# A change to a kernel

A Trainium2 kernel in raw Bass. Each change is traced through the code before it is run; then its result is given, and at the end why.

## The inputs

From the reference program:

~~~python
D_MODEL = 1024
BATCH = 1
SEQ = 256
DEPTH = 2
PLE_DIM = 256
DIFF_HEADS = 8
DIFF_HEAD_DIM = 64
DIFF_V_DIM = 2 * DIFF_HEAD_DIM
MLA_HEADS = 8
MLA_Q_RANK = 384
MLA_KV_RANK = 256
MLA_NOPE_DIM = 64
MLA_ROPE_DIM = 32
MLA_V_DIM = 64
ROPE_THETA = 10000.0
REL_BUCKETS = 32
REL_MAX_DIST = 128
DENSE_FF = 2816
N_EXPERTS = 8
TOP_K = 2
EXPERT_FF = 3584
EXPERT_BLOCK = 128
Q_BLOCK = 128
EPS = 1e-5
DEEPNORM_ALPHA = (2.0 * DEPTH) ** 0.25
DEEPNORM_BETA = (8.0 * DEPTH) ** -0.25
N_DENSE = (DEPTH + 1) // 2
N_MOE = DEPTH // 2
DIFF_Q_COLS = DIFF_HEADS * 2 * DIFF_HEAD_DIM
DIFF_K_COLS = DIFF_HEADS * 2 * DIFF_HEAD_DIM
DIFF_V_COLS = DIFF_HEADS * DIFF_V_DIM
GATE_COLS = 2 * D_MODEL
IN_SIZES = (DIFF_Q_COLS, DIFF_K_COLS, DIFF_V_COLS, MLA_Q_RANK, MLA_KV_RANK, MLA_ROPE_DIM, GATE_COLS)
IN_SPLIT_IDX = [sum(IN_SIZES[:j + 1]) for j in range(len(IN_SIZES) - 1)]
IN_COLS = sum(IN_SIZES)
GRID_W = 64
EPS_2 = 1e-6
A_HEADS = 8
A_KV_HEADS = 2
A_HEAD_DIM = 64
A_BLOCK = 128
def setup_inputs(seed=0):
    out = dict(first_inputs(seed))
    for name, value in second_inputs(seed + 1).items():
        if name != "x":
            out[name + "_2"] = value
    return out
def setup_inputs(seed=0):
    import zlib
    import numpy as np
    out = dict(_drawn_inputs(seed))
    spreads = {}
    factors = {'b_gate': 4.847,
     'diff_subln_g': 3.43,
     'mla_q_norm_g': 4.995,
     'mla_kv_norm_g': 7.088,
     'q_norm_g_2': 8.0,
     'k_norm_g_2': 8.0}
    for name, (base, spread) in spreads.items():
        noise = np.random.default_rng([zlib.crc32(name.encode()), seed]).standard_normal(out[name].shape)
        drawn = base * np.exp(spread * noise) if base else spread * noise
        out[name] = jnp.asarray(drawn.astype(out[name].dtype))
    for name, factor in factors.items():
        out[name] = (out[name] * factor).astype(out[name].dtype)
    return out
~~~

## The kernel

This version passes the check below. Parts that the changes do not touch are left out, as marked.

~~~python
import math
from contextlib import ExitStack
from dataclasses import dataclass
import concourse.bass as bass
from concourse import mybir
from concourse.alu_op_type import AluOpType as ALU
F32 = mybir.dt.float32
F32R = mybir.dt.float32r
I32 = mybir.dt.int32
I16 = mybir.dt.int16
ACT = mybir.ActivationFunctionType
AX = mybir.AxisListType
# ... lines 13 to 18 left out
SLOTS = 96
# ... lines 20 to 42 left out
class Counts:
    def __init__(self, new):
        self.new, self.sems, self.n, self.known, self.found = new, {}, {}, None, {}
    def up(self, name, *keys, by=1):
        if name not in self.sems:
            self.sems[name] = self.new(name)
        self.n[name] = self.n.get(name, 0) + by
        for key in keys:
            self.found[key] = (self.sems[name], self.n[name])
        return self.sems[name], by
    def at(self, *key):
        if self.known is None:
            return None, 0
        return self.known[key]
# ... lines 57 to 236 left out
        self.units, self.unit, self.end, self.whole, self.before = [], {}, [], [], []
# ... lines 238 to 365 left out
        for ex in range(8):
# ... lines 367 to 429 left out
            o += [("t0",) + k for k in K]
            for k in range(1, 6):
                scan = step == 1 and k < 3
                o += [("lq", k) + c for c in K]
                if scan:
                    o += [("s1", l, 0, k - 1)]
                if k in (3, 4):
                    o += [("kd",) + K[k - 3]]
                if k == 5:
                    o += [("dr",) + c for c in K]
                o += [("lu", k) + c for c in K]
                if scan:
                    o += [("s2", l, 0, k - 1)]
                if step == 1 and k == 3:
                    o += [("zn", l)]
            o += fill[1:2] + [("zsig", l)] if step == 0 else []
            o += [("du", l, step)]
            if step == 0:
                o += [("M0", l, 1, d) for d in range(2)]
        for n in range(2):
            o += [("s1", l, 1, n), ("s2", l, 1, n)]
        o += [("dend", l), fill[2], ("odT", l)] + fill[3:]
    def ffn2(self, l):
        a, m, o = self.a, self.m, self.order
        o += [("rms", f"f2{l}"), ("fstart", l)]
        xt = [("xT", f"f2{l}", 1)]
        for cb in range(6):
            for k in range(2):
                o += self.gemm(("up", l, cb, k), "ffn2", m.xT, a["w_up_2"][l], "b", 8, 2816 * k + 512 * cb,
                               min(512, 2816 - 512 * cb), xt)
        self.gemms["up", l, 0, 0].fresh = f"f2{l}"
        need = [("hT2", l, c) for c in range(6)]
        dn = [self.gemm(("dn", l, cb), "ffn2", m.hT2, a["w_down_2"][l], "a", 22, 512 * cb, 512, need) for cb in range(2)]
        o += dn[0][0:1] + [("fend", l)] + dn[0][1:2] + [("flast", l)] + dn[0][2:] + dn[1]
        if l == 1:
            o += [("out", "out")]
class Engine:
    def __init__(self, k, e):
        self.e, self.p, self.m, self.a, self.c = e, k.plan, k.m, k.a, k.counts
        self.at = k.counts.at
        self.prev, self.next_unit, self.tiles = None, 0, 2
        self.last_held = self.p.last
    def up(self, name, *keys):
        sem, by = self.c.up(name, *keys)
        self.prev = (sem, self.c.n[name])
        return sem, by
    def first_inverse(self, K):
        _, step, d = K
        return self.m.A[d][d] if step else self.m.kd[d]
    def spread(self, t, d):
        return self.m.R[d][:, 4:8, :].rearrange("p a b -> p (a b)") if t else self.m.kd[d]
    def psum(self, *key):
        return self.m.ps[self.p.slot[key]]
    def run(self):
        order, j = self.p.order, 0
        while j < len(order):
            if order[j][0] == "begin":
                n = j
                while order[n][0] != "finish":
                    n += 1
                self.experts(j + 1, n)
                j = n
            else:
                self.step(j)
            j += 1
    def step(self, j):
        self.j = j
        n = min(self.p.end[j] + AHEAD, len(self.p.units))
        if j <= self.last_held:
            n = min(n, self.p.next_block)
        self.ahead(n)
        self.do(self.p.order[j])
    def more(self):
        self.ahead(min(self.p.end[self.j] + 1 + AHEAD, len(self.p.units)))
    def ahead(self, n):
        while self.next_unit < n:
            self.weights(self.next_unit)
            self.next_unit += 1
    def weights(self, u):
        pass
# ... lines 510 to 516 stand in the diff
        self.restore(state)
        self.c.n = n
        with self.e.Else():
            self.tiles = 1
            for j in range(j0, j1):
                self.step(j)
    def state(self):
        return self.prev, self.next_unit
    def restore(self, state):
        self.prev, self.next_unit = state
class Tensor(Engine):
    def __init__(self, k, e):
        super().__init__(k, e)
        self.n, self.open, self.free, self.opened = 0, set(), [(), (), (), ()], None
        self.used = [0, 0, 0, 0]
    def state(self):
        return super().state(), self.n, set(self.open), list(self.free), list(self.used)
    def restore(self, state):
        super().restore(state[0])
        self.n, self.open, self.free, self.used = state[1], set(state[2]), list(state[3]), list(state[4])
# ... lines 537 to 543 stand in the diff
        few, self.prev = self.prev, None
        least = {k: v for k, v in self.c.n.items()}
        self.restore(state)
        self.c.n = n
        with self.e.Else():
            self.tiles = 2
            for j in range(j0, j1):
                self.step(j)
        self.prev = few
        self.c.n.update(least)
    def fill(self, key, *free):
        s = min((s for s in range(4) if s not in self.open), key=lambda s: self.used[s])
        self.touch(s)
        for f in self.free[s]:
            self.e.wait_ge(*self.at(*f))
        self.free[s] = free
        self.p.slot[key] = s
        return self.m.ps[s]
    def touch(self, s):
        self.n += 1
        self.used[s] = self.n
    def close(self, *key):
        s = self.p.slot[key]
        self.open.discard(s)
        self.touch(s)
    def do(self, step):
        what, a = step[0], step[1:]
        if what == "u":
            self.unit(*a)
        elif what == "embed":
            self.e.wait_ge(*self.at("ld", "ident"))
            for t in range(2):
                self.normed("x0", t)
        elif what == "tables":
            ps = self.fill(("step",), ("dt",))
            self.e.wait_ge(*self.at("ld", "tb"))
            self.e.wait_ge(*self.at("ld", "step"))
            self.e.matmul(ps[:, 0:8], self.m.step[:, :], self.m.tb[:, :], start=True, stop=True) \
                .then_inc(*self.up("mm_table", ("full", "step")))
        elif what == "far":
            self.distances(*a)
        elif what == "bias":
            self.bias(*a)
        elif what == "cT":
            self.e.wait_ge(*self.at("lnorm", a[0], 1))
            self.turned("mla", self.m.cq, ("cqT", a[0]), 0, 3)
            self.turned("mla", self.m.ck, ("ckT", a[0]), 0, 2)
        elif what == "qTm":
            self.e.wait_ge(*self.at("rope", a[0]))
            q4 = self.m.qr[:, :, :].rearrange("p t (h n) -> p t h n", h=8)
            for nm, src in (("q", q4), ("k", self.m.kk)):
                for h0 in (0, 4):
                    self.heads("mla", src, ("hT" + nm, a[0], h0), h0, 4, 96)
        elif what == "ms":
            self.mla_scores(*a)
        elif what == "mt":
            self.turn_scores("mla", self.m.sm_, ("mt",) + a, ("mexp",) + a, a[1] % 2, 3)
        elif what == "mp":
            self.mla_values(*a)
        elif what == "dstart":
            self.e.wait_ge(*self.at("ob", a[0], 3))
            self.turned("diff", self.m.ob, ("obT", a[0]), 0, 4)
        elif what == "ds":
            self.diff_scores(*a)
        elif what == "dt":
            self.diff_turn(*a)
        elif what == "dp":
            self.diff_values(*a)
        elif what == "oaT":
            self.e.wait_ge(*self.at("dnorm", a[0]))
            self.turned("merge", self.m.oa, ("oaT",) + a, a[1], 4)
        elif what == "mT":
            self.e.wait_ge(*self.at("m", *a))
            self.turned("merge", self.m.m, ("mT",) + a, 4 * a[1], 4)
        elif what == "ln" or what == "rms":
            for t in range(1 if a[0] in self.p.split else 2):
                self.normed(a[0], t)
        elif what == "second":
            self.normed(a[0], 1)
        elif what == "pT":
# ... lines 624 to 694 left out
    def unit(self, g, j):
# ... lines 696 to 740 left out
        else:
            tiles = range(2)
            if early:
# ... lines 744 to 753 left out
                tiles = ()
            for t in tiles:
# ... lines 756 to 906 left out
    def counts(self):
        self.e.wait_ge(*self.at("cnt"))
        self.most = self.e.value_load(self.m.cnt[0:1, 0:1], min_val=0, max_val=256)
# ... lines 910 to 920 left out
    def whole(self, g, j):
        e, m, G, u = self.e, self.m, self.p.gemms[g], self.p.unit[g, j]
        ex, pair, last = g[1], g[0] == "e13", j == len(G.units) - 1
# ... lines 924 to 934 left out
        if self.tiles == 1:
# ... lines 936 to 990 left out
    def lift(self, ex):
# ... lines 992 to 994 left out
        n = SLOTS if self.tiles == 1 else 128
# ... lines 996 to 999 left out
    def upper(self, ex):
        e, m = self.e, self.m
        ps = self.fill(("xu", ex))
        if self.tiles == 1:
# ... lines 1004 to 1024 left out
    def across(self, ex, cb):
# ... lines 1026 to 1028 left out
        if self.tiles == 1:
# ... lines 1030 to 1037 left out
    def scatter(self, q):
# ... lines 1039 to 1048 left out
        for c in range(2):
            out = ps[:, 512 * c:512 * c + 512]
            if self.tiles == 2:
# ... lines 1052 to 1297 left out
class Scalar(Engine):
# ... lines 1299 to 1318 left out
    def do(self, step):
# ... lines 1320 to 1389 left out
        elif what == "counts":
            e.wait_ge(*self.at("cnt"))
            self.most = e.value_load(m.cnt[0:1, 0:1], min_val=0, max_val=256)
        elif what == "lift":
            e.wait_ge(*self.at("full", "xe", a[0], 0))
            n = SLOTS if self.tiles == 1 else 128
            e.activation(m.xe[:, 0:4, 0:n], bands(self.psum("xe", a[0]), 8)[:, 0:4, 0:n], ACT.Copy) \
                .then_inc(*self.up("a_moe", ("xe", a[0], 0)))
        elif what == "upper" and self.tiles == 2:
# ... lines 1399 to 1407 left out
        elif what == "across":
            ex, cb = a
            e.wait_ge(*self.at("full", "ac", ex, cb))
            if self.tiles == 1:
# ... lines 1412 to 1460 left out
            e.wait_ge(*self.at("full", "odT", *a))
            for y, b, q in MIXED:
                e.activation(blocks_of(m.obT3[0])[:, :, q], mixed(self.psum("odT", *a))[:, :, y, b], ACT.Copy) \
                    .then_inc(*self.up("hi_merge2", ("hiT", "odT", y) + a))
        elif what == "mdT":
            self.high("merge2", ("mdT",) + a, bands(self.psum("mdT", *a), 4), m.mT2[0][:, 4 * a[1]:4 * a[1] + 4, :])
        elif what == "fend":
            self.convolved(a[0], 5, 0)
        elif what == "flast":
            self.convolved(a[0], 5, 1)
    def gate_of_expert(self, g, ps):
        e, m, ex, cb = self.e, self.m, g[1], g[2]
        if cb > 1:
            e.wait_ge(*self.at("full", "ac", ex, cb - 2))
        elif ex:
            e.wait_ge(*self.at("full", "ac", ex - 1, 6 - cb))
        if self.tiles == 1:
            e.wait_ge(*self.at("full", *g))
            e.activation(m.hb[:, cb % 2, 0, 0:384].rearrange("p (i n) -> p i n", i=3),
                         ps[:, 0:768].rearrange("p (i c n) -> p i c n", i=3, c=2)[:, :, 0, :], ACT.Silu) \
                .then_inc(*self.up("a_moe", ("hbs", ex, cb)))
            return
        e.wait_ge(*self.at("full", "low", *g))
        e.activation(m.hb[:, cb % 2, 0, :], ps[:, 0:512], ACT.Silu).then_inc(*self.c.up("a_low", ("hbslow", ex, cb)))
        e.wait_ge(*self.at("full", *g))
        e.activation(m.hb[:, cb % 2, 1, :], ps[:, 0:512], ACT.Silu).then_inc(*self.up("a_moe", ("hbs", ex, cb)))
    def product(self, g, G):
        e, m, nm = self.e, self.m, g[0]
        if nm in ("bo", "bd", "wo", "w2", "w3", "oat", "od", "wo2", "dn"):
            if nm == "w3":
                cb, n = g[1], G.w // 128
                e.wait_ge(*self.at("ev", "w3", cb))
                e.activation(m.hT[0][:, 4 * cb:4 * cb + n, :],
                             m.tmp[:, 0:2 * G.w].rearrange("p (k n) -> p k n", n=256), ACT.Copy) \
                    .then_inc(*self.up("hi_ffn", ("hiT", "hT", cb)))
            return
        ps = self.psum(*g)
        if nm == "g":
            return
        if nm == "e13":
            self.gate_of_expert(g, ps)
            return
        e.wait_ge(*self.at("full", *g))
        if nm in ("q", "k"):
            dst = m.qT if nm == "q" else m.kT
            e.activation(dst[:, 4 * g[2]:4 * g[2] + 4, :], bands(ps, 4), ACT.Copy).then_inc(*self.up("a_qkv", ("ev",) + g))
        elif nm == "v":
            e.activation(m.v[:, :, 512 * g[2]:512 * g[2] + 512], bands(ps), ACT.Copy) \
                .then_inc(*self.up("a_qkv", ("ev",) + g))
        elif nm in ("cq", "ck"):
            dst = m.cq if nm == "cq" else m.ck
            e.activation(dst[:, :, :], bands(ps)[:, :, 0:G.w], ACT.Copy).then_inc(*self.up("a_latent", ("ev",) + g))
        elif nm == "uq":
            e.activation(m.qr[:, :, G.n0:G.n0 + G.w], bands(ps)[:, :, 0:G.w], ACT.Copy) \
                .then_inc(*self.up("a_latent", ("ev",) + g))
        elif nm == "ukv":
            cb = g[2]
            for t in range(2):
                pv = ps[:, t * 512:t * 512 + 512].rearrange("p (h n) -> p h n", h=4)
                e.activation(m.kk[:, t, 4 * cb:4 * cb + 4, 0:64], pv[:, :, 0:64], ACT.Copy)
                ins = e.activation(m.vm[:, t, 4 * cb:4 * cb + 4, :], pv[:, :, 64:128], ACT.Copy)
            ins.then_inc(*self.up("a_latent", ("ev",) + g))
        elif nm == "w1":
            if g[1]:
                e.wait_ge(*self.at("ev", "w3", g[1] - 1))
            e.activation(m.sgm[:, 0:2 * G.w], ps[:, 0:2 * G.w], ACT.Sigmoid).then_inc(*self.up("a_ffn", ("sgm", g[1])))
        elif nm == "pp":
            gP = m.gP if g[1] == 0 else m.gP1
            e.activation(gP[:, :, g[2], :], bands(ps), ACT.Copy).then_inc(*self.up("a_ple", ("ev",) + g))
        elif nm == "pg":
            if g[2]:
                e.wait_ge(*self.at("py", g[1], 0))
            e.activation(m.gE[:, :, :], bands(ps), ACT.Sigmoid).then_inc(*self.up("a_ple", ("ev",) + g))
        elif nm == "pr":
            c, o = g[1], 8 if g[1] == 0 else 0
            if c == 0:
                e.activation(m.lgt[:, :, :], bands(ps)[:, :, 0:8], ACT.Copy).then_inc(*self.up("a_route", ("logits",)))
            else:
                e.wait_ge(*self.at("py", 1, c - 1))
            e.activation(m.gE1[:, :, o:THIRD], bands(ps)[:, :, o:THIRD], ACT.Sigmoid).then_inc(*self.up("a_ple", ("ev",) + g))
        elif nm == "e2":
            ex = g[1]
            if ex:
                e.wait_ge(*self.at("stored", ex - 1))
            if self.tiles == 1 and ex == 7:
                ins = e.activation(m.yb[:, 0, 0:512], ps[:, 0:512], ACT.Copy)
            elif self.tiles == 1:
                ins = e.activation(m.yb[:, 0, 0:768], ps[:, 0:768], ACT.Copy)
            else:
                ins = e.activation(m.yb[:, 0, :], ps[:, :], ACT.Copy)
                if ex < 7:
                    ins = e.activation(m.yb[:, 1, :], self.psum("e2u", ex)[:, :], ACT.Copy)
            ins.then_inc(*self.up("a_moe", ("ev",) + g))
            if ex < 7:
                rows = self.a["yd"][256 * ex:256 * ex + 256, :]
                e.wait_ge(*self.prev)
                e.wait_ge(*self.at("ld", "blank", ex))
                if self.tiles == 1:
                    e.dma_start(rows[0:96, 0:768], m.yb[0:96, 0, 0:768]).then_inc(*self.c.up("stored", by=16))
                    e.dma_start(rows[0:96, 768:1024].rearrange("(i p) n -> p i n", p=32),
                                m.yb[96:128, 0, 0:768].rearrange("p (i n) -> p i n", i=3)) \
                        .then_inc(*self.c.up("stored", ("stored", ex), by=16))
                else:
                    for t in range(2):
                        for c in range(2):
                            cols = rows[128 * t:128 * t + 128, :].rearrange("r (i c n) -> r c i n", i=4, c=2)[:, c]
                            e.dma_start(cols, m.yb[:, t, 512 * c:512 * c + 512].rearrange("p (i n) -> p i n", i=4)) \
                                .then_inc(*self.c.up("stored", ("stored", ex), by=16))
        elif nm == "dc":
            if g[2] == 2:
                e.wait_ge(*self.at("tap", g[1], 0))
            e.activation(m.cin[g[2] % 2][:, :, 2:258], bands(ps, 4), ACT.Copy).then_inc(*self.up("a_conv", ("ev",) + g))
        elif nm == "zb":
            zr, k = m.odn[:, :, :, :].rearrange("p t h n -> p t (h n)"), g[2]
            if k == 0:
                e.activation(m.bd[:, :, :], bands(ps)[:, :, 0:32], ACT.Copy).then_inc(*self.up("a_beta", ("bdv", g[1])))
            to, of = (slice(240, 512), slice(0, 272)) if k else (slice(0, 240), slice(32, 272))
            for r, t, y in ROWS:
                ins = e.activation(zr[r, y, to], bands(ps)[r, t, of], ACT.Copy)
            ins.then_inc(*self.up("a_conv", ("ev",) + g))
        elif nm == "gm":
            e.activation(m.gm[:, (g[2] + 2) % 4], bands(ps), ACT.Sigmoid).then_inc(*self.up("a_gate2", ("ev",) + g))
        elif nm == "qa":
            e.activation(m.qk[:, :, 0:8, :], ps[:, :].rearrange("p (t h n) -> p t h n", t=2, n=64), ACT.Copy) \
                .then_inc(*self.up("a_grid", ("ev",) + g))
        elif nm == "ka":
            pv = ps[:, :].rearrange("p (t h n) -> p t h n", t=2, n=64)
            e.activation(m.qk[:, :, 8:10, :], pv[:, :, 0:2, :], ACT.Copy)
            e.activation(m.va[:, :, :, :], pv[:, :, 2:4, :], ACT.Copy).then_inc(*self.up("a_grid", ("ev",) + g))
        elif nm == "up":
            _, l, cb, k = g
            n = G.w // 128
            if (cb, k) == (0, 0):
                e.wait_ge(*self.at("ld", "cwf", l))
                e.wait_ge(*self.at("fzero", l))
            if cb:
                self.convolved(l, cb - 1, k)
                e.wait_ge(*self.at("ftap", l, cb - 1, k))
            e.activation(m.ci[k][:, 0:n, 1:257], ps[:, 0:2 * G.w].rearrange("p (c n) -> p c n", c=n), ACT.Copy) \
                .then_inc(*self.up("a_ffn2", ("ev",) + g))
            e.wait_ge(*self.prev)
            if cb > 1:
                e.wait_ge(*(self.at("hT2", l, cb - 2) if k else self.at("fm", l, cb - 2)))
            for c in range(n):
                wc = m.cwf[:, 22 * k + 4 * cb + c, 0:1]
                ins = e.activation(m.co[cb % 2][k][:, c, :], m.ci[k][:, c, 0:256], ACT.Copy, scale=wc)
            ins.then_inc(*self.up("a_ffn2", ("tap0", l, cb, k)))
    def convolved(self, l, cb, k):
        e, m, co = self.e, self.m, self.m.co[cb % 2]
        n = min(512, 2816 - 512 * cb) // 128
        if k == 0:
            e.wait_ge(*self.at("ftap", l, cb, 0))
            if cb:
                e.wait_ge(*self.at("fm", l, cb - 1))
            e.activation(m.sgf[:, 0:n, :], co[0][:, 0:n, :], ACT.Sigmoid).then_inc(*self.up("a_ffn2", ("fsg", l, cb)))
        else:
            e.wait_ge(*self.at("fm", l, cb))
            e.activation(m.hT2[0][:, 4 * cb:4 * cb + n, :], co[1][:, 0:n, :], ACT.Copy) \
                .then_inc(*self.up("hi_ffn2", ("hiT", "hT2", l, cb)))
    def beta(self, l, k):
        e, m = self.e, self.m
        if k == 0:
            e.wait_ge(*self.at("ld", "al1", l))
            e.wait_ge(*self.at("ld", "al0", l))
            e.activation(m.al[:, 0, :], m.al[:, 0, :], ACT.Exp)
            e.wait_ge(*self.at("sp0", l))
            e.activation(m.sp[:, :, :], m.sp[:, :, :], ACT.Exp).then_inc(*self.up("a_beta", ("sp1", l)))
        elif k == 1:
            e.wait_ge(*self.at("sp2", l))
            e.activation(m.sp[:, :, :], m.sp[:, :, :], ACT.Ln).then_inc(*self.up("a_beta", ("sp3", l)))
        else:
            e.wait_ge(*self.at("dl", l))
            e.activation(m.bd[:, :, 0:16], m.bd[:, :, 0:16], ACT.Sigmoid).then_inc(*self.up("a_beta", ("beta", l)))
    def heads(self, stage, key, dst, h0, hc, dk):
        self.e.wait_ge(*self.at("full", *key))
        self.e.activation(dst[:, h0:h0 + hc, :],
                          self.psum(*key)[0:dk, 0:hc * 256].rearrange("p (h n) -> p h n", h=hc), ACT.Copy) \
            .then_inc(*self.up("a_" + stage, key))
    def soft(self, stage, s, mx, sm, b, parts, ready, key, src=None):
        src = s[:, b] if src is None else src
        self.e.wait_ge(*self.at(*ready))
        for j in range(2):
            for q, o, n in parts:
                c = 2 * j + q
                ins = self.e.activation(s[:, b, j, o:o + n], src[:, j, o:o + n], ACT.Exp, bias=mx[:, b, c:c + 1],
                                        accum_out=sm[:, b, c:c + 1])
        ins.then_inc(*self.up("a_" + stage, key))
    def layernorm(self, tag):
        self.root(("ln", tag, 0))
        if tag != "f1":
            self.tile_high(tag, 0)
# ... lines 1652 to 1741 left out
class Vector(Engine):
# ... lines 1743 to 1764 left out
    def do(self, step):
# ... lines 1766 to 1843 left out
        elif what == "index":
            ex = a[0]
            if ex:
                for h in range(2 if ex == 1 else self.tiles):
# ... lines 1848 to 1852 left out
        elif what == "lift":
# ... lines 1854 to 1856 left out
            n = SLOTS if self.tiles == 1 else 128
# ... lines 1858 to 2187 left out
    def product(self, g, G):
# ... lines 2189 to 2194 left out
        if nm == "e2":
            e.wait_ge(*self.at("full", *g))
            if self.tiles == 1:
# ... lines 2198 to 2262 left out
        elif nm == "e13":
            ex, cb = g[1:]
            if self.tiles == 1:
# ... lines 2266 to 2373 left out
    def experts(self, j0, j1):
        self.e.wait_ge(*self.at("cnt"))
        self.most = self.e.value_load(self.m.cnt[0:1, 0:1], min_val=0, max_val=256)
# ... lines 2377 to 2569 left out
        before = (l, step, 0) if n else (l, 0, 1)
# ... lines 2571 to 2637 left out
class Pool(Engine):
# ... lines 2639 to 2646 left out
    def experts(self, j0, j1):
        self.e.wait_ge(*self.at("cnt"))
        self.most = self.e.value_load(self.m.cnt[0:1, 0:1], min_val=0, max_val=256)
        super().experts(j0, j1)
    def load(self, key, dst, src):
        n = len(self.landed)
        if n >= NLOAD:
            self.e.wait_ge(*self.landed[n - NLOAD])
        name = f"load{n % NLOAD}"
        self.e.dma_start(dst, src).then_inc(*self.c.up(name, ("ld",) + key, by=16))
        self.landed.append((self.c.sems[name], self.c.n[name]))
    def rows(self, key, dst, src, n):
        self.load(key, dst, src.broadcast_to([128, n]))
    def run(self):
        m, a = self.m, self.a
        self.load(("pq",), m.pq[:, :], a["positions_q"])
        self.load(("pk",), m.pk[:, :], a["positions"].partition_broadcast(128).rearrange("p a n -> p (a n)"))
        self.load(("tb",), m.tb[:, :], a["rel_bias_table"])
        self.load(("step",), m.step[:, :], a["c_step"])
        self.load(("own",), m.own[:, :], a["c_own"])
        self.rows(("invf",), m.invf[:, :], a["c_invf"], 16)
        self.load(("cmask",), m.cmask[:, :], a["c_cmask"])
        super().run()
    def do(self, step):
        e, m, w, what, a = self.e, self.m, self.a, step[0], step[1:]
        if what == "angles":
            e.wait_ge(*self.at("cos"))
            self.latent_rows(0)
        elif what == "lnorm":
            i = a[0]
            if i:
                e.wait_ge(*self.at("lam", 0))
            for k, nm in enumerate(("lambda_q1", "lambda_k1", "lambda_q2", "lambda_k2")):
                self.rows(("lq", i, k), m.lq[:, k, :], w[nm][i:i + 1, :], 64)
        elif what == "dstart":
            i = a[0]
            e.wait_ge(*self.at("ob", i, 3))
            self.rows(("sg", i), m.sg[:, :], w["diff_subln_g"][i:i + 1, :], 128)
            for cb in range(4):
                for t in range(2):
                    self.rows(("g", i, cb, t), m.g[:, cb, t, :], w["b_gate"][i:i + 1, 512 * cb:512 * cb + 512], 512)
        elif what == "oaT" and a[1] == 0:
            i = a[0]
            e.wait_ge(*self.at("dnorm", i))
            e.wait_ge(*self.at("ev", "bo", i, 1))
            self.rows(("lg", i), m.lg[:, :], w["ln_mix_g"][i:i + 1, :], 1024)
            self.rows(("lb", i), m.lb[:, :], w["ln_mix_b"][i:i + 1, :], 1024)
        elif what == "mT" and a[1] == 1:
            i = a[0]
            e.wait_ge(*self.at("full", "mT", i, 1))
            self.load(("pf", i), (m.pf if i == 0 else m.pf1)[:, :, :], w["p"][i].rearrange("a (t p) d -> p (a t) d", p=128))
            if i == 0:
                self.rows(("fg", 0), m.fg[:, :], w["ln_ffn_g"][0:1, :], 1024)
                self.rows(("fb", 0), m.fb[:, :], w["ln_ffn_b"][0:1, :], 1024)
                for ex in range(8):
                    blank = w["yd"][256 * ex:256 * ex + 256, :].rearrange("(p s) n -> p (s n)", p=128)
                    self.load(("blank", ex), blank, w["c_blank"])
            else:
                self.rows(("rv",), m.rv[:, :], w["c_rev"], 8)
                self.load(("tri",), m.tri[:, :, :], w["c_tri"])
                self.rows(("iota",), m.iota[:, :], w["c_iota"], 256)
                self.load(("tok",), m.tokf[:, :, :], w["c_tok"])
        elif what == "ln" and a[0] == "f0":
            e.wait_ge(*self.at("ln", "f0", 1))
            self.latent_rows(1)
        elif what == "rows":
            for t in range(2):
                e.wait_ge(*self.at("ln", "m1", t))
                self.load(("xd", t), w["xd"][128 * t:128 * t + 128, :], m.x[:, t, :])
        elif what == "index":
            ex = a[0]
            e.wait_ge(*self.at("idx", ex))
            if ex == 0:
                for t in range(2):
                    e.wait_ge(*self.at("ld", "xd", t))
            else:
                e.wait_ge(*self.at("full", "e13", ex - 1, 0))
            if ex and self.tiles == 1:
                self.taken("xg0", ("xg", ex, 0), m.xg[0:SLOTS, 0, :], w["xd"], m.idx[0:SLOTS, 0:1])
                return
            for h in range(2):
                self.taken(f"xg{h}", ("xg", ex, h), m.xg[:, h, :], w["xd"], m.idx[:, h:h + 1])
        elif what == "fetch":
            t = a[0]
            if t:
                e.wait_ge(*self.at("combined", 0))
            else:
                e.wait_ge(*self.at("row"))
                e.wait_ge(*self.at("ld", "blank", 7))
                e.wait_ge(*self.at("stored", 6))
            for s in range(2):
                self.taken(f"yg{s}", ("yg", t, s), m.yg[:, s, :], w["yd"], m.row[:, s, t:t + 1])
        elif what == "gains":
            e.wait_ge(*self.at("full", "e13", 7, 0))
            for h in range(self.tiles):
                e.wait_ge(*self.at("xg", 7, h))
            self.rows(("fg", 1), m.fg1[:, :], w["ln_ffn_g"][1:2, :], 1024)
            self.rows(("fb", 1), m.fb1[:, :], w["ln_ffn_b"][1:2, :], 1024)
        elif what == "rms" and a[0] == "n0":
            e.wait_ge(*self.at("full", "e2", 7))
            self.rows(("gn", "n0"), m.gn[:, :], w["norm_mix_g_2"][0:1, :], 1024)
            for u in (self.p.next_block, self.p.next_block + 1):
                _, _, kc, _, wd = self.p.units[u]
                n = kc * wd
                e.wait_ge(*self.at("hi", u))
                e.tensor_tensor(m.lo[u % NHL][:, 0:n], m.raw[u % NRAW][:, 0:n], m.hi[u % NHL][:, 0:n].bitcast(F32), ALU.subtract) \
                    .then_inc(*self.up("p_lo", ("lo", u)))
        elif what == "mdT" and a[1] == 1:
            l = a[0]
            e.wait_ge(*self.at("md", *a))
            self.rows(("gn", f"f2{l}"), m.gn[:, :], w["norm_ffn_g_2"][l:l + 1, :], 1024)
        elif what == "fend" and a[0] == 0:
            e.wait_ge(*self.at("hT2", 0, 5))
            self.rows(("gn", "n1"), m.gn[:, :], w["norm_mix_g_2"][1:2, :], 1024)
        elif what == "cstart":
            l = a[0]
            e.wait_ge(*self.at("xT", f"n{l}", 1))
            self.load(("cw", l), m.cw[:, :, :], w["dn_conv_w_2"][l])
            self.load(("gr", l), m.gr[:, :, :, :], w["c_grid"])
            self.rows(("gg", l, 0), m.gg[:, 0, :], w["q_norm_g_2"][l:l + 1, :], 64)
            self.rows(("gg", l, 1), m.gg[:, 1, :], w["k_norm_g_2"][l:l + 1, :], 64)
            self.rows(("al0", l), m.al[:, 0, :], w["dn_a_log_2"][l].rearrange("(x d) h -> x (d h)", x=1), 16)
            self.rows(("al1", l), m.al[:, 1, :], w["dn_dt_bias_2"][l].rearrange("(x d) h -> x (d h)", x=1), 16)
            self.load(("mk", l), m.mk[:, :, :], w["c_dn"])
            self.rows(("ng", l), m.ng[:, :], w["dn_out_norm_g_2"][l:l + 1, :], 64)
        elif what == "dd":
            l = a[0]
            e.wait_ge(*self.at("beta", l))
            e.wait_ge(*self.at("ld", "mk", l))
            e.wait_ge(*self.at("full", "gp", l, 3))
            e.wait_ge(*self.at("full", "ctr", l, 2))
            for t in range(2):
                for d in range(2):
                    e.tensor_tensor(self.spread(t, d).rearrange("p (h n) -> p h n", h=8),
                                    m.bd[:, t, 16 + 8 * d:24 + 8 * d].unsqueeze(2).broadcast_to([128, 8, 64]),
                                    m.mk[:, 1 - d, :].unsqueeze(1).broadcast_to([128, 8, 64]), ALU.mult) \
                        .then_inc(*self.up("p_delta", ("spread", l, t, d)))
        elif what == "zsig":
            zs, zr = m.zs[:, :, :], m.odn[:, :, :, :].rearrange("p t h n -> p t (h n)")
            e.wait_ge(*self.at("zsg", *a))
            e.tensor_tensor(zs, zs, zr, ALU.mult).then_inc(*self.up("p_delta", ("zr",) + a))
        elif what == "zn":
            l = a[0]
            zs = m.zs[:, :, :].rearrange("p t (h n) -> p (t h) n", n=64)
            e.wait_ge(*self.at("zr", l))
            e.wait_ge(*self.at("ld", "ng", l))
            e.tensor_tensor(zs, zs, m.ng[:, :].unsqueeze(1).broadcast_to([128, 16, 64]), ALU.mult) \
                .then_inc(*self.up("p_delta", ("zn", l)))
        elif what == "gram":
            for d in range(2):
                self.delta_decayed(*a, d)
        elif what == "M0":
            self.delta_mask(0, *a)
        elif what == "lq":
            self.delta_mask(*a)
        elif what == "kd":
            l, step, d = a
            t = step ^ d
            heads = lambda x_: x_.rearrange("p (h n) -> p h n", h=8)
            e.wait_ge(*(self.at("full", "o", l, 0, 1) if step else self.at("full", "t0", l, 0, d)))
            e.tensor_tensor(heads(m.kd[d][:, :]), heads(m.qkv[:, 1, t, :]),
                            m.dsm[:, 2, t, 8 * d:8 * d + 8].unsqueeze(2).broadcast_to([128, 8, 64]), ALU.mult) \
                .then_inc(*self.up("p_delta", ("kd",) + a))
        elif what == "fstart":
            l = a[0]
            e.wait_ge(*self.at("xT", f"f2{l}", 1))
            self.load(("cwf", l), m.cwf[:, :, :], w["ffn_conv_w_2"][l])
    def taken(self, name, key, dst, src, index):
        self.e.indirect_dma_start(dst, None, src, bass.IndirectOffsetOnAxis(ap=index, axis=0)) \
            .then_inc(*self.c.up(name, key, by=16))
    def latent_rows(self, i):
        m, w = self.m, self.a
        self.rows(("gq", i), m.gq[:, :], w["mla_q_norm_g"][i:i + 1, :], 384)
# ... lines 2820 to 2843 left out
class Sync(Engine):
# ... lines 2845 to 2847 left out
    def run(self):
        e, m, p = self.e, self.m, self.p
        e.dma_start(m.ident[:, :], self.a["c_ident"]).then_inc(*self.c.up("ident", ("ld", "ident"), by=16))
        for t in range(2):
            e.dma_start(m.x[:, t, :], self.a["x"][0, t * 128:t * 128 + 128, :]).then_inc(*self.c.up(f"x{t}", ("ld", "x", t), by=16))
        o = 0
        for u, (_, _, kc, _, w) in enumerate(p.units):
# ... lines 2855 to 2858 left out
            e.dma_start(m.raw[u % NRAW][:, 0:kc * w], src).then_inc(*self.c.up(f"raw{u % NRAW}", ("raw", u), by=16))
        e.wait_ge(*self.at("ev", "dn", 1, 0))
        for t in range(2):
            e.wait_ge(*self.at("ev", "dn", 1, 1, t))
            e.dma_start(self.out[0, t * 128:t * 128 + 128, :], m.x[:, t, :]).then_inc(*self.c.up("result", ("result",), by=16))
# ... lines 2864 to 2971 left out
~~~

## The check

Each version is built for the chip and then run in the instruction-level simulator with its race detector on. The run must end, and the outputs must be finite and agree with the reference within bounds. A version can fail by a data race, a semaphore race, a deadlock, NaN or inf, wrong values, a read of memory that it has not written, or a refusal by the build. The simulator fills memory that was never written with NaN and refuses most reads of bytes that still belong to an earlier tile. The race detector takes semaphore waits and drains, with what follows from them, as order. Queue order serves between TensorE's matmuls and transposes, except in the row-tile case below; on another engine it does not order a compute instruction's write after an earlier compute instruction's read, whatever the distance. It also counts as data races, when nothing orders them, two engines on one PSUM bank and 32-partition quadrant, reads included; two matmuls from different row tiles of one tiling mode into one bank and quadrant; and two Pool instructions in which different Q7 cores both read or both write the same 16 partitions, the cores being counted from each operand's start partition. A wait on an engine's compute instruction covers its earlier compute instructions. Most reads of SBUF or PSUM bytes last written under another tensor's name are refused, padding included.

## Change 1, to the kernel above

~~~diff
--- before.py
+++ after.py
@@ -510,7 +510,7 @@
     def experts(self, j0, j1):
         state = self.state()
         n = dict(self.c.n)
-        with self.e.If(self.most > SLOTS):
+        with self.e.If(self.most > 70):
             self.tiles = 2
             for j in range(j0, j1):
                 self.step(j)
@@ -537,7 +537,7 @@
     def experts(self, j0, j1):
         state = self.state()
         n = dict(self.c.n)
-        with self.e.If(self.most <= SLOTS):
+        with self.e.If(self.most <= 70):
             self.tiles = 1
             for j in range(j0, j1):
                 self.step(j)
~~~

### Trace

1. Hunk 1, `Engine.experts` (Scalar, Vector and Pool): the two-tile arm is taken at `most > 70` instead of `most > SLOTS` (96). Hunk 2, `Tensor.experts`: the one-tile arm is taken at `most <= 70`. No shape, buffer or bank changes. What moves is which arm runs for counts 71 to 96, and with it `xg`, `xe`, `hb`, `yb`, `yd` and the semaphores `a_moe`, `a_low`, `stored`, `xg0`, `xg1`.

2. Do the engines agree on the arm? `> 70` with an Else and `<= 70` with an Else are complements. The value is loaded from the same `m.cnt[0:1, 0:1]` after `at("cnt")` in Tensor, Scalar, Vector and Pool. At 70 all take one tile, at 71 all take two. Agreement holds.

3. Does a lower bound break capacity? One tile offers SLOTS = 96 rows and now receives at most 70. Two tiles gather `m.xg[:, h, :]` for h = 0, 1, which is 256 rows, the `max_val`. Capacity closes both ways, and `SLOTS` still sizes the one-tile slices.

4. Does the arm really flip? 256 tokens with TOP_K 2 give 512 assignments over 8 experts, a mean of 64. A maximum above 70 is very likely. Whether it was already above 96 cannot be computed here; a SLOTS of 96 suggests it was not. A count in 71..96 makes the two-tile arm run for the first time under the check.

5. How do static waits serve two arms? `up` does `self.found[key] = (self.sems[name], self.n[name])`, and `at` returns `self.known[key]`, one value per key. In `Engine.experts` the two-tile arm is traced first, then `self.c.n = n`, then the Else with `tiles = 1`. A key recorded in both arms keeps the one-tile value. The assignment of `known` is in left-out lines; the printed `at` has no arm in its key.

6. Are the counts equal in `a_moe`? Gate of expert: one-tile increments `a_moe` once; two-tile sends the low half to `a_low` through `self.c.up` and the other to `a_moe` once. Lift is one in both arms. `e2` increments `a_moe` once in either. These printed steps match. Parts of `upper` and `across` are left out.

7. `xg1`: for ex > 0, one-tile returns after `xg0`, so `("xg", ex, 1)` keeps its two-tile value, and `("xg", ex, 0)` is 16 per expert in both. That closes too.

8. `stored`: one-tile issues two DMAs per expert, 32 in all: `rows[0:96, 0:768]` and the `yb[96:128]` part. Two-tile loops `for t in range(2)` and `for c in range(2)`, four DMAs, 64 in all. Recorded last are the one-tile values: ("stored", 0) = 32, ("stored", 3) = 128, ("stored", 6) = 224. Real two-tile totals are 64, 256 and 448.

9. Trip ex = 0, two tiles: four stores leave `yb[:, 0]` and `yb[:, 1]`. Trip ex = 1: `e.wait_ge(*self.at("stored", ex - 1))` waits for 32 while four increments of 16 are outstanding. Could queue order make that the first two? The Trainium skill's DMA page says HWDGE completion is not FIFO per issuing engine, and only the full count shows landing. So different increments can meet this wait. The next `e.activation(m.yb[:, 0, :], ...)` and `m.yb[:, 1, :]` overwrite bytes that stores may still read.

10. Middle trip ex = 4: the wait is 128, already reached by experts 0 and 1, so it orders nothing about expert 3. Last: Pool's `fetch` waits `stored` 224 of 448 and then gathers from `yd`, unordered with the later stores. Does another wait cover them? `blank` 7, `row` and `combined` are not store completions; `e.wait_ge(*self.prev)` covers the activations before the DMA, not the stores.

11. In `Tensor.experts`, `least` and `few` restore the one-tile totals after the Else; extra low increments sit on separate names where printed. Nothing further is found there, with the bodies mostly left out.

12. Ranking: the earliest fault is Scalar's wait of 32 at expert 1 against four increments, ambiguous on every schedule once the two-tile arm runs. The data races on `yb` and `yd` follow behind it. A pass remains possible if the maximum stays at or below 70, was already above 96, or unseen lines keep the values apart. The forecast is a semaphore race.

Verdict before the run: it fails with a semaphore race (chance of passing: 30 in 100).

### Result

The version failed with a semaphore race.

~~~text
SemaphoreRace: Activation (I-2664) waits for semaphore $145 stored >= 32, which can be met by Activation (I-2605) (incremented it to 16), Activation (I-2606) (incremented it to 32) and also by Activation (I-2607) (incremented it to 48), Activation (I-2608) (incremented it to 64): on hardware the wait may pass after either.
~~~

## Trying a fix

Steps 8 and 9 found it: the 32 is `("stored", 0)` from the one-tile arm, while I-2605 to I-2608 are the two-tile arm's four stores, 16 each. A repair can give equal totals per expert; four one-tile stores also mend `fetch`, which waits outside Scalar.

~~~diff
--- before.py
+++ after.py
@@ -1557,8 +1557,10 @@
                 e.wait_ge(*self.at("ld", "blank", ex))
                 if self.tiles == 1:
-                    e.dma_start(rows[0:96, 0:768], m.yb[0:96, 0, 0:768]).then_inc(*self.c.up("stored", by=16))
-                    e.dma_start(rows[0:96, 768:1024].rearrange("(i p) n -> p i n", p=32),
-                                m.yb[96:128, 0, 0:768].rearrange("p (i n) -> p i n", i=3)) \
-                        .then_inc(*self.c.up("stored", ("stored", ex), by=16))
+                    for c in range(2):
+                        e.dma_start(rows[0:96, 384 * c:384 * c + 384], m.yb[0:96, 0, 384 * c:384 * c + 384]) \
+                            .then_inc(*self.c.up("stored", by=16))
+                        e.dma_start(rows[0:96, 768:1024].rearrange("(i p) n -> p i n", p=32)[:, :, 128 * c:128 * c + 128],
+                                    m.yb[96:128, 0, 0:768].rearrange("p (i n) -> p i n", i=3)[:, :, 128 * c:128 * c + 128]) \
+                            .then_inc(*self.c.up("stored", ("stored", ex), by=16))
                 else:
                     for t in range(2):
~~~

Both arms now add 64 to `stored` per expert, so the wait at expert 1 is 64 and the one in `fetch` is 448, each met only by every store it must cover. The halves move the same bytes to the same places, with no new buffer or semaphore. The risk is a second fault in the two-tile arm, likely first run here, whose `upper`, `across` and Vector lines are mostly left out. The count repair itself looks firm; that arm lowers the chance. Chance of passing: 70 in 100.

The patched version passed the check.

The pass bears out the equal totals: the patch cures the fault and keeps the limit of 70, though it was not run on a chip. It gives up the two larger stores of the one-tile arm for four smaller ones. Those new lines were built, but with the same counts the two-tile arm likely ran again, so they are not proven by the run. `upper`, `across` and most Vector lines of the two-tile arm are left out, so for them only the pass speaks.

## Why change 1 failed

Among DMA increments on one semaphore, one that a wait did not count is safe only when it is ordered after the wait, or after the increments that the wait counted. The third and fourth stores, issued before the wait and with no wait among the four, have neither order, because by the Trainium skill's DMA page they need not complete in issue order. On a chip `yb` could be overwritten under a running store. The kernel before the change has the same stores and waits and passed, so there the threshold of `SLOTS` kept the test's counts out of the two-tile arm.

The trace in hindsight. Step 9 decided it, on the counts of step 8. Step 4 guessed from `SLOTS` and the mean of 64 that the arm would flip; the third and fourth store increments show that the two-tile arm ran. Step 12 wrongly kept a maximum already above 96 as a way to pass: the kernel before, with the same stores and waits, would then have failed its own check. Step 5 left the assignment of `known` open; the awaited count settles that the one-tile value is used. Steps 6 and 11 rest partly on left-out lines; the pass shows no further fault in the arm that ran. The `yb` and `yd` races of steps 9 and 10 were not run to a report; in the patched version both waits take the full count of either arm.

To carry over. When a changed threshold sends a run into the other arm of a branch, count each semaphore's increments in both arms against the single value recorded per key, above all where the arms issue different numbers of DMAs.
